# A change to a kernel

A Trainium2 kernel in raw Bass. Each change is traced through the code before it is run; then its result is given, and at the end why.

## The inputs

From the reference program:

~~~python
D_MODEL = 2048
BATCH = 1
SEQ = 256
DEPTH = 2
DEC_BATCH = 8
DEC_SEQ = 8
PAST_LEN = 2048
PAGE_SIZE = 128
N_META = 16
EPS = 1e-6
MLSTM_HEADS = 4
MLSTM_DV = D_MODEL // MLSTM_HEADS
MLSTM_DK = MLSTM_DV // 2
MLSTM_CHUNK = 64
QK_WIDTH = MLSTM_HEADS * MLSTM_DK
V_WIDTH = MLSTM_HEADS * MLSTM_DV
MLSTM_IN_WIDTH = 2 * QK_WIDTH + 2 * V_WIDTH + 2 * MLSTM_HEADS
POOL_WINDOWS = (2, 4, 8, 16)
POOL_GROUPS = len(POOL_WINDOWS)
POOL_GROUP_DIM = D_MODEL // POOL_GROUPS
POOL_PAD = max(POOL_WINDOWS) - 1
D_FF = (8 * D_MODEL // 3 + 127) // 128 * 128
CONV_WIDTH = 3
CONV_PAD = CONV_WIDTH - 1
N_MLSTM_LAYERS = (DEPTH + 1) // 2
N_POOL_LAYERS = DEPTH // 2
kernel_name = 'mlstm_pool_hybrid_decode_step'
~~~

The reference program's inputs, by name, type and shape:

~~~text
x_prompt: float32 [1, 256, 2048]
x_sample: float32 [8, 8, 2048]
state_mlstm_C: float32 [1, 8, 4, 256, 512]
state_mlstm_n: float32 [1, 8, 4, 256]
state_mlstm_m: float32 [1, 8, 4]
state_pool: float32 [1, 8, 15, 2048]
state_ffn_conv: float32 [2, 8, 2, 5504]
meta_tokens: float32 [16, 2048]
norm_mix: float32 [2, 2048]
norm_ffn: float32 [2, 2048]
norm_final: float32 [2048]
w_mlstm_in: float32 [1, 2048, 6152]
b_mlstm_gate: float32 [1, 8]
g_mlstm_out: float32 [1, 2048]
w_mlstm_out: float32 [1, 2048, 2048]
w_pool: float32 [1, 4, 512, 512]
pool_scale: float32 [1, 2048]
w_up: float32 [2, 2048, 11008]
conv_w: float32 [2, 3, 5504]
conv_b: float32 [2, 5504]
w_down: float32 [2, 5504, 2048]
~~~

## The kernel

This version passes the check below. Parts that the changes do not touch are left out, as marked.

~~~python
from contextlib import ExitStack
import concourse.bass as bass
from concourse import mybir
F32 = mybir.dt.float32
F32R = mybir.dt.float32r
ALU = mybir.AluOpType
ACT = mybir.ActivationFunctionType
P = 128
D = 2048
KT = D // P
META, SEQ = 16, 256
NP = META + SEQ
NB, NS = 8, 8
T = NP + NB * NS
H, DK, DV = 4, 256, 512
QK_W = H * DK
V_W = H * DV
EPS = 1e-6
F = 5504
FT = F // P
TOK = [(0, 128), (128, 128), (256, T - 256)]
TL = TOK[2][1]
PADW = 15
CW = 512
SLOTS = 4
X0, X1, X2, XW = 0, NP, NP + NP - 128, NP + NP - 128 + TL
SEQW = PADW + NS
UW = PADW + NP + NB * SEQW
GW = 2 + NP + NB * (2 + NS)
BIG = -1.0e38
C_HEAD = 3 * (KT // 2) + 4 * 2
C_FFN0 = H * C_HEAD
PASS_T = 8
N_PASS = FT // PASS_T
C_PASS = 4 * (KT // 2) + 4 * (PASS_T // 2)
TAIL_T = FT - N_PASS * PASS_T
C_TAIL = 2 * (KT // 2) + 4 * 2
C_POOL = C_FFN0 + N_PASS * C_PASS + C_TAIL
C_FFN1 = C_POOL + 4 * 2
HB = 2 * N_PASS + 1
C_END = C_FFN1 + N_PASS * C_PASS + C_TAIL
E_HEAD = 12 + 16
E_FFN0 = H * E_HEAD
E_PASS = 16 + 16
E_TAIL = 2 * TAIL_T + 16
E_POOL = E_FFN0 + N_PASS * E_PASS + E_TAIL
E_FFN1 = E_POOL + 16
E_END = E_FFN1 + N_PASS * E_PASS + E_TAIL
G0 = [0, META - 2]
A0 = [0, META]
class Chain:
    def __init__(self, eng, sem):
        self.eng, self.sem, self.base, self.n = eng, sem, 0, 0
    def __call__(self, ins):
        ins.then_inc(self.sem, 1)
        self.n += 1
        self.eng.wait_ge(self.sem, self.base + self.n)
    def mark(self, ins):
        ins.then_inc(self.sem, 1)
        self.n += 1
    def sync(self):
        self.eng.wait_ge(self.sem, self.base + self.n)
def wait_apart(eng, passed, semaphore, value):
    eng.wait_ge(semaphore, value)
    eng.sem_inc(passed, 1)
def program(nc, I, O):
    with ExitStack() as ctx:
        def sb(name, shape, dt=F32):
            return ctx.enter_context(nc.sbuf_tensor(name, shape, dt))
        def sem(name):
            return ctx.enter_context(nc.semaphore(name))
        bank = [ctx.enter_context(nc.psum_tensor(f"bank{i}", [P, 512], F32)) for i in range(8)]
        SA, SB = bank[0:4], bank[4:8]
        YB = [SA[2], SA[3], SA[0], SA[1]] + SB
        x = sb("x", [P, KT, T])
        xh = sb("xh", [P, KT, T], F32R)
        xl = sb("xl", [P, KT, T], F32R)
# ... lines 78 to 109 left out
        AREA = 15700
        area = sb("area", [P, AREA])
        def view(at, n, parts=P):
            assert at + n <= AREA
            return area[0:parts, at:at + n]
# ... lines 115 to 121 left out
        X = view(6528, XW)
# ... lines 123 to 127 left out
        WI = view(9216, NB * NS)
# ... lines 129 to 145 left out
        E = view(0, 4 * GW).rearrange("p (f t) -> p f t", t=GW)
# ... lines 147 to 155 left out
        U = view(7668, KT * UW).rearrange("p (f t) -> p f t", t=UW)
        Wa, Wb = (view(at, 2 * UW).rearrange("p (f t) -> p f t", t=UW) for at in (1920, 6644))
        PD = view(4224, 4 * T).rearrange("p (f t) -> p f t", t=T)
# ... lines 159 to 163 left out
        def seqs(ap, pad=0):
            return ap.rearrange("p (b s) -> p b s", s=NS + pad)[:, :, pad:]
# ... lines 166 to 174 left out
        st_sq, st_squ = sem("square_ready"), sem("square_used")
        xh_done, xl_done = sem("xh_done"), sem("xl_done")
        ssq_ready, rms_mm, rt_ready, r_ready = sem("ssq_ready"), sem("rms_mm"), sem("rt_ready"), sem("r_ready")
        wgg_ready, gates_mm = sem("wgg_ready"), sem("gates_mm")
# ... lines 179 to 190 left out
        cp_ready, cst_ready, cst_stored = sem("cp_ready"), sem("cst_ready"), sem("cst_stored")
        n_ready, n_read, nst_step = sem("n_ready"), sem("n_read"), sem("n_new")
        ss_done, z_ready, z_sqrt, hn_ready = sem("ss_done"), sem("z_ready"), sem("z_sqrt"), sem("hn_ready")
        ht_ready, hf_ready, hh_ready, hl_ready = sem("ht_ready"), sem("hf_ready"), sem("hh_ready"), sem("hl_ready")
        hb_landed = [sem(f"hb_landed{s}") for s in range(2)]
        hist_mm, hist_read, tail_mm, tail_read = sem("hist_mm"), sem("hist_read"), sem("tail_mm"), sem("tail_read")
        tail_stored = [sem(f"tail_stored{s}") for s in range(2)]
        tap0_ready, taps_ready, silu_ready = sem("tap0_ready"), sem("taps_ready"), sem("silu_ready")
        gx_ready, u_pads, u_ready = sem("gx_ready"), sem("u_pads"), sem("u_ready")
        in_pool, ph_mm, ph_read, pd_ready = sem("in_pool"), sem("ph_mm"), sem("ph_read"), sem("pd_ready")
        last_ready, hrow_ready = sem("last_ready"), sem("hrow_ready")
        pt_mm, pt_read = sem("pt_mm"), sem("pt_read")
        y_ready, y_mm, no_mm, no_read = sem("y_ready"), sem("y_mm"), sem("no_mm"), sem("no_read")
        y_read = [sem("y_read_scalar"), sem("y_read_vector")]
        stored, pool_stored = sem("stored"), sem("pool_stored")
        block = ctx.enter_context(nc.Block())
        w_in = I["w_mlstm_in"][0].rearrange("(k p) n -> p k n", p=P)
        w_out = I["w_mlstm_out"][0].rearrange("(k p) n -> p k n", p=P)
        w_pool = [I["w_pool"][0, g].rearrange("(k p) n -> p k n", p=P) for g in range(4)]
# ... lines 210 to 212 left out
        def _(sp):
            def chunk(c, k, parts):
                s = k % SLOTS
                if not (isinstance(c, int) and c + k < SLOTS):
                    sp.wait_ge(lo_done, c + (k - SLOTS + 1))
                for to, src in parts:
                    sp.dma_start(to(w_raw[:, s]), src).then_inc(raw_landed[s], 16)
            def by_row(w, k0, c0, n=CW):
                return [(lambda r, j=j: r[:, j, 0:n], w[:, bass.ds(k0 + j, 1), bass.ds(c0, n)].rearrange("p a n -> p (a n)"))
                        for j in range(2)]
            def one_row(w, k0, c0):
                return [(lambda r, j=j: r[:, 0, j * 256:j * 256 + 256],
                         w[:, bass.ds(k0, 1), bass.ds(c0 + j * 256, 256)].rearrange("p a n -> p (a n)"))
                        for j in range(2)]
# ... lines 227 to 250 left out
            def c_load(h, b):
                if not (isinstance(h, int) and h == 0 and b < 4):
                    sp.wait_ge(c_stored[b % 4], 32 * h + 16 * (b // 4))
                src = I["state_mlstm_C"][0, b].rearrange("h (k p) v -> p (h k) v", p=P)
                sp.dma_start(Cr[:, b % 4], src[:, bass.ds(2 * h, 2), :]).then_inc(c_landed[b % 4], 16)
            def head(h, c):
                for k in range(KT // 2):
                    chunk(c, k, [(lambda r, j=j: r[:, :, j * DK:(j + 1) * DK],
                                  w_in[:, 2 * k:2 * k + 2, bass.ds(j * QK_W + h * DK, DK)]) for j in range(2)])
                for blk in range(2):
                    if blk == 1:
                        if isinstance(h, int) and h == 0:
                            sp.wait_ge(gcol_mm, 1)
                        for b in range(4):
                            c_load(h, b)
                    for k in range(KT // 2):
                        chunk(c, 8 + 8 * blk + k, by_row(w_in, 2 * k, 2 * QK_W + blk * V_W + h * DV))
                for n in range(4):
                    for k in range(2):
                        chunk(c, 24 + 2 * n + k, by_row(w_out, h * 4 + 2 * k, n * CW))
                dst = O["C_sample"][0]
                for b in range(NB):
                    sp.wait_ge(c_updated, NB * h + b + 1)
                    sp.dma_start(dst[b].rearrange("h (k p) v -> p (h k) v", p=P)[:, bass.ds(2 * h, 2), :],
                                 Cr[:, b % 4]).then_inc(c_stored[b % 4], 16)
                    if 1 <= b <= 4:
                        c_load(h, b - 1 + 4)
            def ffn(i, c, j, nq, nt):
                def histories():
                    for q in range(nq):
                        if not isinstance(j, int) or j:
                            sp.wait_ge(hist_mm, i * HB + 2 * j + q - 1)
                        elif i == 0:
                            sp.wait_ge(hl_ready, 4 * H)
                        else:
                            sp.wait_ge(hist_mm, HB)
                        sp.dma_start(hb[:, q, 0:nt * P],
                                     I["state_ffn_conv"][i].rearrange("b r f -> (b r) f")[:, bass.ds((j * 8 + 4 * q) * P, nt * P)]
                                     ).then_inc(hb_landed[q], 16)
                k0 = 0
                for q in range(nq):
                    for a in range(2):
                        for k in range(KT // 2):
                            if (q, a, k) == (0, 0, SLOTS):
                                histories()
                            chunk(c, k0 + k, by_row(w_up[i], 2 * k, a * F + (j * 8 + 4 * q) * P, nt * P))
                        k0 += KT // 2
                kd = nq * nt
                for n in range(4):
                    if n == 2 and i == 0 and nt < 4:
                        sp.wait_ge(hl_ready, 4 * H + FT)
                        sp.dma_start(pbuf, I["state_pool"][0].rearrange("b r d -> (b r) d")).then_inc(in_pool, 16)
                    for k in range(0, kd, 2):
                        f = by_row if k + 1 < kd else one_row
                        chunk(c, k0, f(w_down[i], j * 8 + k, n * CW))
                        k0 += 1
# ... lines 307 to 339 left out
        def _(pe):
            def split_products(out, kt, s, j, m, xhk, xlk, first, last):
                wh, wl = w_hi[:, s, j, m:m + P], w_lo[:, s, j, m:m + P]
                pe.matmul(out, wh, xhk, start=first, stop=False)
                pe.matmul(out, wh, xlk, start=False, stop=False)
                return pe.matmul(out, wl, xhk, start=False, stop=last)
            def gemm(banks, c, k0, nkt, nt, xhi, xlo, c0, free=None, guard=None, fresh=None, amid=None):
                for i in range((nkt + 1) // 2):
                    if amid and i in amid:
                        amid[i]()
                    s = (k0 + i) % SLOTS
                    pe.wait_ge(lo_done, c + (k0 + i + 1))
                    if fresh:
                        fresh(2 * i)
                    for t in range(nt):
                        if i == 0 and free:
                            free(t)
                        if i == 0 and guard and t in guard:
                            pe.wait_ge(*guard[t])
                        for j in range(min(2, nkt - 2 * i)):
                            kt = 2 * i + j
                            mm_ = split_products(banks[t][:, c0:T], kt, s, j, t * P, xhi[:, kt, c0:T], xlo[:, kt, c0:T],
                                                 kt == 0, kt == nkt - 1)
                    mm_.then_inc(chunk_used, 1)
            def after(e):
                return lambda t: pe.wait_ge(evac, e + (t + 1))
            pe.wait_ge(consts, 1)
            for s, (t0, n) in enumerate(TOK):
# ... lines 368 to 396 left out
            def sum_squares(out, k):
                pe.wait_ge(ssq_ready, k)
                pe.matmul(out, ones[:, :], acc[:, :], start=True, stop=True).then_inc(rms_mm, 1)
            def head(h, c, e):
                first = isinstance(h, int)
                pe.wait_ge(xl_done, KT)
                def stabilisers():
                    if first:
                        pe.wait_ge(rows_ready, 1)
                        for s, (t0, n) in enumerate(TOK):
                            pe.transpose(SB[2][0:n, s * 8:s * 8 + 4], row[8][0:H, t0:t0 + n], ident[0:H, 0:H])
                            m_ = pe.transpose(SB[2][0:n, s * 8 + 4:s * 8 + 8], mtrow[:, t0:t0 + n], ident[0:H, 0:H])
                        m_.then_inc(gcol_mm, 1)
                    else:
                        pe.wait_ge(evac, e)
                    pe.wait_ge(mrow_ready, h + 1)
                    pe.matmul(SB[3][:, 0:T], ones[0:H, :], mm[:, :], start=True, stop=True).then_inc(mb_ready, 1)
# ... lines 414 to 419 left out
                def scores():
                    pe.wait_ge(evac, e + 4)
                    for s, (x0, t0, t1, n) in enumerate(((X0, 0, NP, P), (X1, P, NP, P), (X2, 2 * P, T, TL))):
                        for k in range(2):
                            m_ = pe.matmul(SA[0][0:n, x0:x0 + t1 - t0], qk[:, 2 + k, s * P:s * P + n], qk[:, k, t0:t1],
                                           start=(k == 0), stop=(k == 1))
                    m_.then_inc(s_ready, 1)
                    for k in range(2):
                        for s, (t0, n) in enumerate(TOK):
                            m_ = pe.transpose(SA[1 + k][0:n, s * P:(s + 1) * P], qk[:, 2 + k, t0:t0 + n], ident[:, :])
                    m_.then_inc(kt_ready, 1)
                def values():
                    pe.wait_ge(evac, e + 8)
                    pe.wait_ge(ps_ready, h + 1)
                    pe.wait_ge(ktok_ready, h + 1)
                    for f in range(4):
                        for s, (t0, n) in enumerate(TOK):
                            m_ = pe.transpose(SA[f][0:n, s * P:(s + 1) * P], v[:, f, t0:t0 + n], ident[:, :])
                        m_.then_inc(vt_ready, 1)
                gemm(SB, c, 8, KT, 4, xh, xl, 0, free=None if first else after(e - 4), guard=guard, amid={2: scores})
                gemm(SB, c, 16, KT, 4, xh, xl, 0, free=after(e + 4), amid={3: values})
                pe.wait_ge(vtok_v, h + 1)
                pe.wait_ge(vtok_a, h + 1)
# ... lines 443 to 479 left out
                def prompt_state(k):
                    pe.wait_ge(wkp_ready, h + 1)
                    pe.wait_ge(ss_done, 3 * h + 3)
                    pe.wait_ge(hn_ready, 3 * h + k + 1)
                    for s, (t0, n) in enumerate(TOK):
                        m_ = pe.matmul(SA[k][:, :], wkp[0:n, s, k * P:(k + 1) * P], vtok[0:n, s, :],
                                       start=(s == 0), stop=(s == 2))
                    m_.then_inc(cp_ready, 1)
# ... lines 488 to 500 left out
                    m_ = pe.matmul(out[:, 0:1], ktok[:, 1, k * P:(k + 1) * P], X[:, X2 - 1:X2], start=False, stop=True)
                m_.then_inc(n_ready, 1)
                guard = {0: (cst_ready, 2 * h + 1), 1: (cst_ready, 2 * h + 2), 3: (n_read, h + 1)}
                for n in range(4):
                    gemm((SA, SB)[n % 2], c, 24 + 2 * n, 4, 4, hh, hl, 0,
                         free=after(e + 4 + 4 * n) if n >= 2 else None, guard=guard if n == 0 else None,
                         fresh=(lambda kt: pe.wait_ge(hl_ready, 4 * h + (kt + 2))) if n == 0 else None)
            def ffn(i, c, e, j, nq, nt, amid_last=None):
                first = isinstance(j, int) and j == 0
                fresh = (lambda kt: pe.wait_ge(xl_done, (1 + 2 * i) * KT + kt + 2)) if first else None
                n_q = nq * nt
                eb = 0
                k0 = 0
                for q in range(nq):
                    hj = i * HB + 2 * j + q
                    def history():
                        pe.wait_ge(evac, e + eb)
                        if first and q == 0 and i == 1:
                            pe.wait_ge(pt_read, 8)
                        wait_apart(pe, pe_passed, hb_landed[q], 16 * (j + 1 + (i * (N_PASS + 1 - q))))
                        for t in range(nt):
                            m_ = pe.transpose(SB[2][:, t * 2 * NB:(t + 1) * 2 * NB], hb[:, q, t * P:(t + 1) * P],
                                              ident[0:2 * NB, 0:2 * NB])
                        m_.then_inc(hist_mm, 1)
                    amid = {4: history}
                    if first and q == 0 and i == 1:
                        amid = {1: lambda: pool_tails(0), 4: lambda: pool_tails(1), 6: history}
                    gemm(SA, c, k0, KT, nt, xh, xl, G0[i], free=after(e + (eb - 8)), fresh=fresh if q == 0 else None,
                         guard={2: (tail_read, hj)} if q == 1 else None, amid=amid)
                    k0 += KT // 2
                    if first and q == 0:
                        pe.wait_ge(evac, e)
                        sum_squares(SB[3][:, 0:T], (1, 3)[i])
                    guard = {2: (hist_read, hj + 1)}
                    if first and q == 0:
                        guard[3] = (rt_ready, (2, 4)[i])
                    gemm(SB, c, k0, KT, nt, xh, xl, A0[i], free=after(e + (eb - 4)), guard=guard,
                         amid={4: lambda: tails(q, nt, hj + 1)})
                    k0 += KT // 2
                    eb += 2 * nt
                hj = i * HB + 2 * j + nq
                for n in range(4):
                    if n == 0:
                        free = lambda t: pe.wait_ge(evac, e + (eb - nt))
                    elif n == 1:
                        free = lambda t: pe.wait_ge(evac, e + eb)
                    else:
                        free = after(e + (eb + 4 * n - 8))
                    gemm((SA, SB)[n % 2], c, k0, n_q, 4, hh, hl, A0[i], free=free, guard={2: (tail_read, hj)} if n == 0 else None,
                         fresh=(lambda kt: pe.wait_ge(hl_ready, 4 * H + i * FT + 8 * j + min(kt + 2, n_q))) if n == 0 else None,
                         amid={1: amid_last} if n == 3 and amid_last else None)
                    k0 += (n_q + 1) // 2
            def tails(q, nt, n):
                pe.wait_ge(last_ready, n)
                for t in range(nt):
                    m_ = pe.transpose(SA[2][0:2 * NB + 2, t * P:(t + 1) * P], last[:, q, t], ident[:, :])
                m_.then_inc(tail_mm, 1)
            def pool_history():
                pe.wait_ge(evac, E_POOL - 4)
                pe.wait_ge(in_pool, 16)
                for kt in range(KT):
                    m_ = pe.transpose(SA[kt // 4][:, (kt % 4) * 120:(kt % 4) * 120 + 120], pbuf[:, kt * P:(kt + 1) * P],
                                      ident[0:120, 0:120])
                m_.then_inc(ph_mm, 1)
            def pooling():
                pe.wait_ge(evac, E_POOL)
                sum_squares(SB[3][:, 0:T], 2)
                for g in range(4):
                    guard = [{t: (ph_read, 4) for t in range(4)}, {3: (rt_ready, 3)}, None, None][g]
                    gemm((SA, SB)[g % 2], C_POOL, 2 * g, 4, 4, xh[:, 4 * g:4 * g + 4], xl[:, 4 * g:4 * g + 4], 0,
                         free=after(E_POOL + 4 * g - 8) if g >= 2 else None, guard=guard,
                         fresh=lambda kt: pe.wait_ge(xl_done, 2 * KT + 4 * g + kt + 2))
            def pool_tails(samples):
                if samples:
                    pe.wait_ge(pt_read, 4)
                    pe.wait_ge(hrow_ready, KT)
                else:
                    pe.wait_ge(evac, E_POOL + 16)
                for kt in range(KT):
                    n, rows = (NB * PADW, hrow[:, kt]) if samples else (PADW, U[:, kt, NP:NP + PADW])
                    m_ = pe.transpose(SB[kt // 4][0:n, (kt % 4) * P:(kt % 4 + 1) * P], rows, ident[:, :])
                m_.then_inc(pt_mm, 1)
            def normalisers():
                pe.wait_ge(evac, E_END - 4)
                for k in range(2):
                    m_ = pe.transpose(SA[0][0:NB * H, k * P:(k + 1) * P], nT[:, k].rearrange("p b h -> p (b h)"), ident[:, :])
                m_.then_inc(no_mm, 1)
                for k in range(2):
                    m_ = pe.transpose(SA[1][0:H, k * P:(k + 1) * P], nP[:, k], ident[:, :])
                m_.then_inc(no_mm, 1)
# ... lines 591 to 627 left out
        def _(act):
            def hi(c, k):
                s = k % SLOTS
                if isinstance(c, int) and c + k >= C_END:
                    return
                act.wait_ge(raw_landed[s], c * 8 + 32 * (k // SLOTS + 1))
                if not (isinstance(c, int) and c + k < SLOTS):
                    act.wait_ge(chunk_used, c + (k - SLOTS + 1))
                nc.scalar.activation(w_hi[:, s], w_raw[:, s], ACT.Copy).then_inc(hi_done, 1)
            def his(c, k0, k1):
                for k in range(k0, k1):
                    hi(c, k)
            def hand_over(stage, n, chunks=None, root=None):
                e = (0, E_FFN0, E_POOL, E_FFN1, E_END)[stage] - 16
                gain = (0, 2, 1, 3, 4)[stage] * KT
# ... lines 643 to 663 left out
            def rms(ps, k):
                act.wait_ge(rms_mm, k)
                nc.scalar.activation(rt[:, :], ps[:, 0:T], ACT.Sqrt, bias=eps[:, :], scale=1.0 / D).then_inc(rt_ready, 1)
            def sqrt_table():
                nc.scalar.activation(warm[:, :], eps[:, :], ACT.Sqrt).then_inc(warmed, 1)
            his(0, 0, SLOTS)
            act.wait_ge(st_ev, 13)
            for kt in range(KT):
                nc.scalar.activation(xh[:, kt], x[:, kt], ACT.Copy, scale=par[:, kt:kt + 1]).then_inc(xh_done, 1)
                if kt >= 4:
                    act.wait_ge(st_squ, kt - 3)
# ... lines 675 to 681 left out
            def head(h, c, e):
                first = isinstance(h, int) and h == 0
                his(c, 4, 9)
                if first:
                    act.wait_ge(gcol_a, 1)
                    nc.scalar.activation(gcol[:, :, 1], gcol[:, :, 1], ACT.Exp, scale=-1.0).then_inc(gcol_em, 1)
                act.wait_ge(mb_read, h + 1)
                nc.scalar.activation(X, X, ACT.Exp)
                nc.scalar.activation(WI, WI, ACT.Exp).then_inc(x_exp, 1)
                his(c, 9, 14)
                act.wait_ge(kt_ready, h + 1)
                for k in range(2):
# ... lines 694 to 696 left out
                m_.then_inc(ktok_ready, 1)
                his(c, 14, 22)
                for f in range(2):
                    act.wait_ge(vt_ready, 4 * h + f + 1)
# ... lines 701 to 703 left out
                m_.then_inc(vtok_a, 1)
                his(c, 22, 23)
                act.wait_ge(vtok_a, h + 1)
                act.wait_ge(vtok_v, h + 1)
                nc.scalar.activation(vh[0:TL, :], vtok[0:TL, 2, :], ACT.Copy).then_inc(vh_ready, 1)
                def keys_high(b0, b1):
                    for b in range(b0, b1):
                        act.wait_ge(wkb_ready, NB * h + b + 1)
                        nc.scalar.activation(wkbh[0:TL, b % 2], wkb[0:TL, b % 2], ACT.Copy).then_inc(wkbh_ready, 1)
                keys_high(0, 2)
                his(c, 23, 28)
                act.wait_ge(evac, e + 12)
                nc.scalar.activation(o, o, ACT.Sigmoid).then_inc(sig_done, 1)
# ... lines 717 to 726 left out
                for k in range(2):
                    act.wait_ge(cp_ready, 2 * h + k + 1)
                    if not first:
                        act.wait_ge(cst_stored, 16 * h)
                    nc.scalar.activation(Cst[:, k], SA[k][:, :], ACT.Copy).then_inc(cst_ready, 1)
# ... lines 732 to 738 left out
                for n in range(4):
                    his(c, 28 + 2 * n, 30 + 2 * n)
                    if isinstance(h, int) and h == H - 1:
                        hand_over(1, n)
            def ffn(i, c, e, j, nq, nt):
                first = isinstance(j, int) and j == 0
                a0 = A0[i]
                eb = k0 = 0
                for q in range(nq):
                    hj = i * HB + 2 * j + q
                    pooled = i == 1 and first and q == 0
                    if pooled:
                        his(c, 4, 5)
                        act.wait_ge(pt_mm, 1)
                        act.wait_ge(hrow_ready, KT)
                        for n in range(4):
                            nc.scalar.activation(pstp[:, n * 512:(n + 1) * 512], SB[n][0:PADW, :], ACT.Copy).then_inc(pt_read, 1)
                        his(c, 5, 8)
                        act.wait_ge(pt_mm, 2)
                        for n in range(4):
                            nc.scalar.activation(psto[:, n * 512:(n + 1) * 512], SB[n][0:NB * PADW, :],
                                                 ACT.Copy).then_inc(pt_read, 1)
                        act.wait_ge(pt_read, 8)
                        act.dma_start(O["pool_prompt"][0, 0], pstp).then_inc(pool_stored, 16)
                        act.dma_start(O["pool_sample"][0].rearrange("b r d -> (b r) d"), psto).then_inc(pool_stored, 16)
                        his(c, 8, 10)
                    else:
                        his(c, k0 + 4, k0 + 8)
                    act.wait_ge(hist_mm, hj + 1)
                    if not (i == 0 and first and q == 0):
                        act.wait_ge(last_ready, hj)
                        act.wait_ge(taps_ready, i * FT + 8 * j + 4 * q)
                    else:
                        act.wait_ge(e_zero, 1)
                    nc.scalar.activation(E[:, 0:nt, 2 + NP:].rearrange("p f (b s) -> p f b s", s=NS + 2)[:, :, :, 0:2],
                                         SB[2][:, 0:nt * 2 * NB].rearrange("p (f b s) -> p f b s", b=NB, s=2),
                                         ACT.Copy).then_inc(hist_read, 1)
                    his(c, k0 + (10 if pooled else 8), k0 + 12)
                    if first and q == 0:
                        rms(SB[3], (1, 3)[i])
                    for t in range(nt):
                        act.wait_ge(evac, e + (eb + t + 1))
                        nc.scalar.activation(Tt[:, t, a0:GW - 2], E[:, t, a0 + 2:GW], ACT.Identity,
                                             bias=cp[:, 3, 4 * q + t:4 * q + t + 1],
                                             scale=cp[:, 2, 4 * q + t:4 * q + t + 1]).then_inc(tap0_ready, 1)
                    for t in range(nt):
                        act.wait_ge(taps_ready, i * FT + 8 * j + (4 * q + t + 1))
                        nc.scalar.activation(Tt[:, t, a0:GW - 2], Tt[:, t, a0:GW - 2], ACT.Silu).then_inc(silu_ready, 1)
                    his(c, k0 + 12, k0 + 16)
                    tails(i, j, q, nt, hj + 1)
                    his(c, k0 + 16, k0 + 19)
                    for t in range(nt):
                        act.wait_ge(evac, e + (eb + nt + t + 1))
# ... lines 792 to 796 left out
                if nt < 4:
                    if i == 0:
                        act.wait_ge(u_pads, 1)
                    for n in range(4):
                        if i == 0 and n == 3:
                            def root():
                                sqrt_table()
                                rms(SB[3], 2)
                            hand_over(2, n, lambda: his(c, k0 + 4 + n * nd, k0 + 4 + (n + 1) * nd), root)
                            continue
                        his(c, k0 + 4 + n * nd, k0 + 4 + (n + 1) * nd)
                        hand_over((2, 4)[i], n)
                        if i == 1 and n == 2:
# ... lines 810 to 812 left out
                else:
                    his(c, k0 + 4, k0 + 4 + 4 * nd)
            def tails(i, j, q, nt, n):
                act.wait_ge(tail_mm, n)
                if not (i == 0 and isinstance(j, int) and j == 0):
                    act.wait_ge(tail_stored[q], 32 * (j + i * (N_PASS + 1 - q)))
                nc.scalar.activation(tst[:, q, 0:nt * P], SA[2][0:2 * NB + 2, 0:nt * P], ACT.Copy).then_inc(tail_read, 1)
                act.wait_ge(tail_read, n)
                cols = bass.ds((j * 8 + 4 * q) * P, nt * P)
                act.dma_start(O["conv_prompt"][i, 0][:, cols], tst[0:2, q, 0:nt * P]).then_inc(tail_stored[q], 16)
                act.dma_start(O["conv_sample"][i].rearrange("b r f -> (b r) f")[:, cols],
                              tst[2:2 * NB + 2, q, 0:nt * P]).then_inc(tail_stored[q], 16)
            def pooling():
# ... lines 826 to 830 left out
                for g in range(4):
                    for t in range(4):
                        act.wait_ge(pd_ready, 2 * g + t // 2 + 1)
                        nc.scalar.activation(xh[:, 4 * g + t], PD[:, t], ACT.Copy).then_inc(xh_done, 1)
                    if g:
                        his(C_POOL, 2 + 2 * g, 4 + 2 * g)
                for n in range(4):
                    if n == 2:
                        his(C_POOL, 10, 12)
                    hand_over(3, n)
            head(0, 0, 0)
# ... lines 842 to 864 left out
        def _(dve):
            step = Chain(dve, dve_step)
            V = nc.vector
            def lo(c, k):
                s = k % SLOTS
                if isinstance(c, int) and c + k >= C_END:
                    return
                dve.wait_ge(hi_done, c + (k + 1))
                V.tensor_tensor(w_lo[:, s], w_raw[:, s], w_hi[:, s].bitcast(F32), ALU.subtract).then_inc(lo_done, 1)
            def los(c, k0, k1):
                for k in range(k0, k1):
                    lo(c, k)
            def x_low(stage, gain, c0, k0, k1):
                for kt in range(k0, k1):
                    dve.wait_ge(xh_done, stage * KT + kt + 1)
                    V.scalar_tensor_tensor(xl[:, kt, c0:], x[:, kt, c0:], par[:, gain * KT + kt:gain * KT + kt + 1],
                                           xh[:, kt, c0:].bitcast(F32), ALU.mult, ALU.subtract).then_inc(xl_done, 1)
            def inv_rms(k):
                dve.wait_ge(rt_ready, k)
                V.reciprocal(rbc[:, :], rt[:, :]).then_inc(r_ready, 1)
                dve.wait_ge(r_ready, k)
            def add_to_x(banks, n, c0):
                for t in range(4):
                    V.tensor_tensor(x[:, 4 * n + t, c0:], banks[t][:, c0:T], x[:, 4 * n + t, c0:], ALU.add).then_inc(evac, 1)
# ... lines 889 to 924 left out
            def head(h, c, e):
                first = isinstance(h, int) and h == 0
                if not first:
                    dve.wait_ge(mb_ready, h)
                V.tensor_scalar(mm[:, :], mrow[:, :], negeye[:, bass.ds(h, 1)], None, ALU.mult).then_inc(mrow_ready, 1)
                los(c, 4, 9)
                if first:
# ... lines 932 to 980 left out
                dve.wait_ge(vh_ready, h + 1)
                V.tensor_tensor(vl[0:TL, :], vtok[0:TL, 2, :], vh[0:TL, :].bitcast(F32), ALU.subtract).then_inc(vl_ready, 1)
                los(c, 24, 27)
                dve.wait_ge(chunk_used, c + 24)
# ... lines 985 to 995 left out
                def new_states(b0, b1):
                    for b in range(b0, b1):
                        dve.wait_ge(cnew_ready, NB * h + b + 1)
                        for k in range(2):
                            m_ = V.scalar_tensor_tensor(Cr[:, b % 4, k], Cr[:, b % 4, k], WI[:, NS * b + NS - 1:NS * b + NS],
                                                        SB[2 * (b % 2) + k][:, :], ALU.mult, ALU.add)
                        m_.then_inc(c_updated, 1)
# ... lines 1003 to 1008 left out
                for s, (t0, n) in enumerate(TOK):
                    V.tensor_scalar(hn[0:n, s], SA[s][0:n, :], stat[0:n, 7, s:s + 1], None, ALU.mult).then_inc(hn_ready, 1)
                new_states(NB - 1, NB)
                dve.wait_ge(ht_ready, h + 1)
# ... lines 1013 to 1015 left out
                for f in range(4):
                    dve.wait_ge(hh_ready, 4 * h + f + 1)
                    V.tensor_tensor(hl[:, f], hf[:, f], hh[:, f].bitcast(F32), ALU.subtract).then_inc(hl_ready, 1)
                dve.wait_ge(n_ready, h + 1)
                for k in range(2):
# ... lines 1021 to 1033 left out
            def qmb(k):
                return qm[:, k].rearrange("p (b s) -> p b s", s=TL + NS)[:, :, META:META + NS]
            def ffn(i, c, e, j, nq, nt):
                first = isinstance(j, int) and j == 0
                a0, g0 = A0[i], G0[i]
                eb = k0 = 0
                V.tensor_copy(cp[:, :, 0:nq * nt], cpar[:, i, :, bass.ds(8 * j, nq * nt)])
                for q in range(nq):
                    los(c, k0 + 4, k0 + 11)
                    if first and q == 0:
                        inv_rms((2, 4)[i])
                    dve.wait_ge(chunk_used, c + (k0 + 8))
                    if not (i == 0 and first and q == 0):
                        dve.wait_ge(last_ready, i * HB + 2 * j + q)
                    if i == 1 and first and q == 0:
                        dve.wait_ge(pt_mm, 2)
                    for t in range(nt):
                        V.tensor_tensor(E[:, t, 2 + g0:2 + NP], SA[t][:, g0:NP], rbc[:, g0:NP], ALU.mult)
                        V.tensor_tensor(seqs(E[:, t, 2 + NP:], 2), seqs(SA[t][:, NP:T]), seqs(rbc[:, NP:T]), ALU.mult).then_inc(evac, 1)
                    lo(c, k0 + 11)
                    dve.wait_ge(hist_read, i * HB + 2 * j + q + 1)
                    for t in range(nt):
                        f = 4 * q + t
                        dve.wait_ge(tap0_ready, i * FT + 8 * j + (f + 1))
                        step(V.scalar_tensor_tensor(Tt[:, t, a0:GW - 2], E[:, t, a0 + 1:GW - 1], cp[:, 1, f:f + 1],
                                                    Tt[:, t, a0:GW - 2], ALU.mult, ALU.add))
                        V.scalar_tensor_tensor(Tt[:, t, a0:GW - 2], E[:, t, a0:GW - 2], cp[:, 0, f:f + 1],
                                               Tt[:, t, a0:GW - 2], ALU.mult, ALU.add).then_inc(taps_ready, 1)
                    for t in range(nt):
                        dve.wait_ge(silu_ready, i * FT + 8 * j + (4 * q + t + 1))
                        V.tensor_tensor(Sp[:, t, a0:NP], Tt[:, t, a0:NP], rbc[:, a0:NP], ALU.mult)
                        m_ = V.tensor_tensor(seqs(Sp[:, t, NP:T]),
                                             Tt[:, t, 2 + NP:].rearrange("p (b s) -> p b s", s=NS + 2)[:, :, 0:NS],
                                             seqs(rbc[:, NP:T]), ALU.mult)
                        step.mark(m_)
                    los(c, k0 + 12, k0 + 19)
                    dve.wait_ge(chunk_used, c + (k0 + 16))
                    step.sync()
                    for t in range(nt):
                        V.tensor_tensor(fh[:, t, a0:], SB[t][:, a0:T], Sp[:, t, a0:], ALU.mult).then_inc(evac, 1)
                    for t in range(nt):
                        dve.wait_ge(hh_ready, 4 * H + i * FT + 8 * j + (4 * q + t + 1))
                        V.tensor_tensor(hl[:, 4 * q + t, a0:], fh[:, t, a0:], hh[:, 4 * q + t, a0:].bitcast(F32),
                                        ALU.subtract).then_inc(hl_ready, 1)
                    lo(c, k0 + 19)
                    k0 += KT
                    eb += 2 * nt
                nd = (nq * nt + 1) // 2
                for n in range(4):
                    early = nd - 1 if nt == 4 else 0
                    los(c, k0 + 4, k0 + 4 + early)
                    dve.wait_ge(chunk_used, c + (k0 + nd))
                    add_to_x((SA, SB)[n % 2], n, a0)
                    los(c, k0 + 4 + early, k0 + 4 + nd)
                    k0 += nd
            def pooling():
                inv_rms(3)
                def out(g):
                    los(C_POOL, 4 + 2 * g, 6 + 2 * g)
                    dve.wait_ge(chunk_used, C_POOL + 2 * g + 2)
                    for t in range(4):
                        f = 4 * g + t
                        V.scalar_tensor_tensor(x[:, f], (SA, SB)[g % 2][t][:, 0:T], par[:, 6 * KT + f:6 * KT + f + 1], x[:, f],
                                               ALU.mult, ALU.add).then_inc(evac, 1)
                def prompt(ap):
                    return ap[:, :, PADW:PADW + NP]
                def samples(ap):
                    return ap[:, :, PADW + NP:].rearrange("p f (b s) -> p f b s", s=SEQW)[:, :, :, PADW:]
                dve.wait_ge(tail_stored[0], 32 * (N_PASS + 1))
                dve.wait_ge(tail_stored[1], 32 * N_PASS)
                for p in range(KT // 2):
                    g = p // 2
                    w = 2 << g
                    u = U[:, 2 * p:2 * p + 2]
                    pd = PD[:, p % 2 * 2:p % 2 * 2 + 2]
                    if p == 0:
                        dve.wait_ge(gx_ready, 2)
# ... lines 1111 to 1115 left out
                        dve.wait_ge(u_ready, p)
                    dve.wait_ge(ph_read, g + 1)
                    src, n, at = u, 1, 0
                    while n < w:
                        at += n
                        to = (Wa, Wb)[n in (2, 8)]
                        step(V.tensor_tensor(to[:, :, at:], src[:, :, at:], src[:, :, at - n:UW - n], ALU.add))
                        src, n = to, 2 * n
                    if p >= 2:
                        dve.wait_ge(xl_done, 2 * KT + 2 * p - 2)
                    step.mark(V.scalar_tensor_tensor(pd[:, :, 0:NP], prompt(src), 1.0 / w, prompt(u), ALU.mult, ALU.subtract))
                    for t in range(2):
                        V.scalar_tensor_tensor(seqs(pd[:, t, NP:]), seqs(src[:, t, PADW + NP:], PADW), 1.0 / w,
                                               seqs(u[:, t, PADW + NP:], PADW), ALU.mult, ALU.subtract)
                    step.sync()
                    few = pd[:, :, 0:w - 1]
                    step(V.tensor_tensor(few, prompt(src)[:, :, 0:w - 1], rc[:, 0:w - 1].unsqueeze(1).to_broadcast([P, 2, w - 1]),
                                         ALU.mult))
                    V.tensor_tensor(few, few, prompt(u)[:, :, 0:w - 1], ALU.subtract).then_inc(pd_ready, 1)
                    if g and p % 2:
                        out(g - 1)
                out(3)
            step.base, step.n, before = 0, step.n, step.n
            head(0, 0, 0)
            per, step.n = step.n - before, before
            with dve.Fori(1, H - 1) as h:
                step.base = h * per
                head(h, h * C_HEAD, h * E_HEAD)
            step.base, step.n = (H - 1) * per, before
            head(H - 1, (H - 1) * C_HEAD, (H - 1) * E_HEAD)
            dve.wait_ge(hl_ready, 4 * H)
            V.memset(E[:, :, 0:2], 0.0).then_inc(e_zero, 1)
            for i, c, e in ((0, C_FFN0, E_FFN0), (1, C_FFN1, E_FFN1)):
                if i == 1:
                    x_low(3, 3, G0[1], 0, KT)
                before, base = step.n, step.base
                ffn(i, c, e, 0, 2, 4)
                per, step.n = step.n - before, before
                with dve.Fori(1, N_PASS) as j:
                    step.base = j * per + base
                    ffn(i, c + j * C_PASS, e + j * E_PASS, j, 2, 4)
                step.base = (N_PASS - 1) * per + base
                ffn(i, c + N_PASS * C_PASS, e + N_PASS * E_PASS, N_PASS, 1, TAIL_T)
                if i == 0:
# ... lines 1160 to 1164 left out
            for i in range(1, 12, 2):
                s, q = i % 3, i // 3
                n = NB * NS if s == 2 else P
                dve.wait_ge(y_mm, i + 1)
                V.tensor_scalar(ytok[0:n, s, q * 512:(q + 1) * 512], YB[i % 8][0:n, :], stat[0:n, 6, s:s + 1], None,
                                ALU.mult).then_inc(y_read[1], 1)
        @block.gpsimd
        def _(pool):
            step = Chain(pool, pool_step)
            G = nc.gpsimd
# ... lines 1175 to 1203 left out
            def sum_of_squares(k):
                pool.wait_ge(rms_mm, k - 1) if k > 1 else None
                for kt in range(KT):
                    pool.wait_ge(st_sq, k * KT + kt + 1)
                    if kt:
                        pool.wait_ge(st_squ, k * KT + kt)
                        m_ = G.tensor_tensor(acc[:, :], acc[:, :], sqf[:, kt % 4], ALU.add)
                    else:
                        m_ = G.tensor_copy(acc[:, :], sqf[:, 0])
                    m_.then_inc(st_squ, 1)
                pool.wait_ge(st_squ, k * KT + KT)
                pool.sem_inc(ssq_ready, 1)
            def head(h):
                first = isinstance(h, int)
                pool.wait_ge(pm_ready, h + 1)
                pool.wait_ge(ktok_ready, h + 1)
                for b in range(NB):
                    if not (first and b < 2):
                        wait_apart(pool, pool_passed, cnew_ready, NB * h + b - 1)
                    col = X2 + META + NS * b + NS - 1
                    G.tensor_scalar(wkb[0:TL, b % 2], ktok[0:TL, 2], X[0:TL, col:col + 1], None, ALU.mult).then_inc(wkb_ready, 1)
                    wait_apart(pool, pool_passed, wkbh_ready, NB * h + b + 1)
                    G.tensor_tensor(wkbl[0:TL, b % 2], wkb[0:TL, b % 2], wkbh[0:TL, b % 2].bitcast(F32),
                                    ALU.subtract).then_inc(wkbl_ready, 1)
                    if b == 1:
                        G.tensor_scalar(wkp[:, 0], ktok[:, 0], X[:, X1 - 1:X1], None, ALU.mult)
                        G.tensor_scalar(wkp[:, 1], ktok[:, 1], X[:, X2 - 1:X2], None, ALU.mult)
                        G.tensor_scalar(wkp[0:TL, 2], ktok[0:TL, 2], X[0:TL, X2 + META - 1:X2 + META], None,
                                        ALU.mult).then_inc(wkp_ready, 1)
            head(0)
            with pool.Fori(1, H) as h:
                head(h)
            def last_rows(i, e, j, nq, nt):
                for q in range(nq):
                    n = i * HB + 2 * j + q
                    if not (isinstance(j, int) and j == 0):
                        pool.wait_ge(tail_mm, n - 1)
                    elif i:
                        pool.wait_ge(tail_mm, HB)
                    for t in range(nt):
                        wait_apart(pool, pool_passed, evac, e + (2 * nt * q + t + 1))
                        m_ = G.tensor_copy(last[:, q, t].rearrange("p (b s) -> p b s", s=2),
                                           E[:, t, NP - NS:].rearrange("p (b s) -> p b s", s=NS + 2)[:, :, NS:])
                    m_.then_inc(last_ready, 1)
# ... lines 1248 to 1252 left out
            for i, e in ((0, E_FFN0), (1, E_FFN1)):
# ... lines 1254 to 1257 left out
                if i == 0:
                    sum_of_squares(2)
                    pool.wait_ge(r_ready, 3)
                    def times_r(p):
                        u = U[:, 2 * p:2 * p + 2]
                        pool.wait_ge(gx_ready, 2 * p + 2)
                        G.tensor_tensor(u[:, :, PADW:PADW + NP], u[:, :, PADW:PADW + NP],
                                        rbc[:, 0:NP].unsqueeze(1).to_broadcast([P, 2, NP]), ALU.mult)
                        own = u[:, :, PADW + NP:].rearrange("p f (b s) -> p f b s", s=SEQW)[:, :, :, PADW:]
                        G.tensor_tensor(own, own, seqs(rbc[:, NP:]).unsqueeze(1).to_broadcast([P, 2, NB, NS]),
                                        ALU.mult).then_inc(u_ready, 1)
                    times_r(1)
                    for p in range(KT // 2):
                        if p + 2 < KT // 2:
                            times_r(p + 2)
                        for kt in range(2 * p, 2 * p + 2):
                            pool.wait_ge(xh_done, 2 * KT + kt + 1)
                            G.tensor_tensor(xl[:, kt], PD[:, kt % 4], xh[:, kt].bitcast(F32), ALU.subtract).then_inc(xl_done, 1)
                        G.tensor_copy(hrow[:, 2 * p:2 * p + 2].rearrange("p f (b s) -> p f b s", s=PADW),
                                      U[:, 2 * p:2 * p + 2, PADW + NP:].rearrange("p f (b s) -> p f b s", s=SEQW)[:, :, :, NS:]
                                      ).then_inc(hrow_ready, 2)
                    sum_of_squares(3)
            sum_of_squares(4)
INPUTS = ["x_prompt", "x_sample", "state_mlstm_C", "state_mlstm_n", "state_mlstm_m", "state_pool", "state_ffn_conv",
          "meta_tokens", "norm_mix", "norm_ffn", "norm_final", "w_mlstm_in", "b_mlstm_gate", "g_mlstm_out",
          "w_mlstm_out", "w_pool", "pool_scale", "w_up", "conv_w", "conv_b", "w_down"]
OUTPUTS = [("y_prompt", (1, SEQ, D)), ("y_sample", (NB, NS, D)), ("C_prompt", (1, 1, H, DK, DV)), ("n_prompt", (1, 1, H, DK)),
# ... lines 1285 to 1287 left out
def kernel(**inputs):
# ... lines 1289 to 1292 left out
    arrays, I, O = {}, {}, {}
    for name in INPUTS:
        a = np.ascontiguousarray(inputs[name])
        arrays[f"in_{name}"] = a
        I[name] = nc.dram_tensor(f"in_{name}", a.shape, mybir.dt.from_np(a.dtype), kind="ExternalInput").ap()
    for name, shape in OUTPUTS:
        O[name] = nc.dram_tensor(f"out_{name}", shape, F32, kind="ExternalOutput").ap()
# ... lines 1300 to 1303 left out
~~~

## The check

Each version is built for the chip and then run in the instruction-level simulator with its race detector on. The run must end, and the outputs must be finite and agree with the reference within bounds. A version can fail by a data race, a semaphore race, a deadlock, NaN or inf, wrong values, a read of memory that it has not written, or a refusal by the build. The simulator fills memory that was never written with NaN and refuses most reads of bytes that still belong to an earlier tile.

## Change 1, to the kernel above

~~~diff
--- before.py
+++ after.py
@@ -1134,7 +1134,9 @@
                     V.tensor_tensor(few, few, prompt(u)[:, :, 0:w - 1], ALU.subtract).then_inc(pd_ready, 1)
                     if g and p % 2:
                         out(g - 1)
+                x_low(3, 3, G0[1], 0, KT // 2)
                 out(3)
+                x_low(3, 3, G0[1], KT // 2, KT)
             step.base, step.n, before = 0, step.n, step.n
             head(0, 0, 0)
             per, step.n = step.n - before, before
@@ -1146,8 +1148,6 @@
             dve.wait_ge(hl_ready, 4 * H)
             V.memset(E[:, :, 0:2], 0.0).then_inc(e_zero, 1)
             for i, c, e in ((0, C_FFN0, E_FFN0), (1, C_FFN1, E_FFN1)):
-                if i == 1:
-                    x_low(3, 3, G0[1], 0, KT)
                 before, base = step.n, step.base
                 ffn(i, c, e, 0, 2, 4)
                 per, step.n = step.n - before, before
~~~

### Trace

1. The diff, hunk by hunk.
   - Hunk 1: inside the vector queue's `pooling()`, `x_low(3, 3, G0[1], 0, KT // 2)` goes before `out(3)`, and `x_low(3, 3, G0[1], KT // 2, KT)` goes after it. They read `xh`, `x` and `par`, write `xl[:, 0:8]` then `xl[:, 8:16]`, wait on `xh_done` and increment `xl_done`.
   - Hunk 2: the `i == 1` call over `0..KT` is removed. Its waits were `xh_done` 49 to 64, and they move with the calls. No space, shape or name changes.

2. Operand legality and bytes: 16 calls remain, with `c0 = G0[1] = 14` and gain 3 unchanged. They are the same SBUF operands on the same engine.

3. Does the first half read finished `x` and `xh`? `x_low` waits `xh_done` >= 3*16+kt+1, which is 49..56. The scalar queue supplies these from `hand_over(3, 0)` and `hand_over(3, 1)`, whose body is partly left out; its base `e = E_FFN1 - 16 = E_POOL` points at the evacuations of `out(0)` and `out(1)`. Both calls precede the new code, because `out(g-1)` runs at p=3, 5 and 7. Nothing after p=7 rewrites `x[:, 0:8]`: `out(2)` touches tiles 8..11.

4. Is `xl[:, 0:8]` still being read by TensorE? Pool gemm g reads `xl[:, 4*g:4*g+4]`. `out(1)` waits `chunk_used` C_POOL+4, which covers gemms 0 and 1. The stage-2 writes of tiles 0..7 precede those matmuls through their `fresh` waits, so the overwrite is ordered. For the second half, `out(3)` waits C_POOL+8, which covers all four gemms.

5. Could the early wait deadlock? Scalar reaches `hand_over(3, 0)` after all stage-2 copies, which need `pd_ready` 8; vector has given that by p=7. `his(C_POOL, 10, 12)` stands at n==2, after `hand_over(3, 1)`. Gemm 3 uses chunks C_POOL+6 and +7, split by `out(1)`'s `los(C_POOL, 6, 8)`. Nothing printed needs `out(3)` before `xh_done` 56; squares for later tiles need only `sum_of_squares(3)`, which follows the GpSimd p loop. No cycle shows.

6. Who increments `xl_done` now? Stage 2 comes from GpSimd: `G.tensor_tensor(xl[:, kt], PD[:, kt % 4], xh[:, kt]...)...then_inc(xl_done, 1)`, taking the value from 32 to 48. Stage 3 comes from vector, 48 to 64. The waits are absolute counts, so stage 3 must start after 48. In the old placement `out(3)` came first; its `chunk_used` C_POOL+8 wait follows gemm 3, whose last `fresh` wait is 2*16+12+2+2 = 48. That put every GpSimd increment before any vector one.

7. Does the new placement keep that order? The last wait before the first half is `out(2)`'s `chunk_used` C_POOL+6, so gemm 2 is done. Gemm 2 waited for 2*16+8+2+2 = 44 only. The increments for tiles 12..15 (45..48) are not covered. The vector wait `xl_done` 2*KT+2p-2 at p=7 also gives just 44.

8. Does `xh_done` 49 cover them? Scalar's copy for tile 15 makes it 48, and `hand_over(3, 0)` follows on the scalar queue. GpSimd waits on the same 48 before it subtracts tile 15, and it also has an `hrow` copy between tiles 13 and 14. No printed wait on scalar makes tile 0 of stage 3 follow GpSimd's subtraction. The Trainium skill says engines run in parallel and synchronize only through semaphores.

9. Could squares supply the order? The opening loop lets four squares run ahead of `st_squ`, so with four `sqf` slots tiles 0..3 can pass without `sum_of_squares(3)`. If `hand_over` keeps that spacing, only later tiles are tied to the GpSimd p loop.

10. The reader with numbers: gemm 3 waits 46 for its first pair and 48 for its second. With GpSimd at 44, two vector increments for tiles 0 and 1 reach 46 while `xl[:, 12]` is unwritten for stage 2; four reach 48. With GpSimd at 46, two vector increments meet the 48 wait in place of tiles 14 and 15. TensorE could then read a stale low part.

11. Second half: it starts after `chunk_used` C_POOL+8, so it adds no new mixing; ffn waits for at least 3*16+2 = 50 and reads stage 3 in order.

12. Weighing: data movement through `x` and `xh` closes, and no cycle shows. The fault is that gemm 3's waits at 46 and 48 on `xl_done` can be met by two engines' increments in either order. A data race on `xl[:, 12:16]` is its consequence on some schedules. The forecast is a semaphore race; what could overturn it is an unseen wait in `hand_over`.

Verdict before the run: it fails with a semaphore race (chance of passing: 11 in 100).

### Result

The version failed with a semaphore race.

~~~text
SemaphoreRace: DVE (I-15936) increments semaphore 125:xl_done from 48 to 49 and is not ordered after PE (I-8231)'s wait for it >= 46, which can be met by Pool (I-17146) (incremented it to 45), Pool (I-17148) (incremented it to 46) and also by Pool (I-17146) (incremented it to 45) and this update: on hardware the wait may pass after either.
~~~

## Trying a fix

Step 12, resting on steps 7 and 10, found this: PE's wait for `xl_done` >= 46 counts Pool's 45 and 46, but DVE's 48-to-49 increment is ordered after neither. DVE must wait for all 48 counts before its first `x_low`.

~~~diff
--- before.py
+++ after.py
@@ -1135,4 +1135,5 @@
                     if g and p % 2:
                         out(g - 1)
+                dve.wait_ge(xl_done, 3 * KT)
                 x_low(3, 3, G0[1], 0, KT // 2)
                 out(3)
~~~

Waiting for 3 * KT = 48 orders all vector increments of stage 3 after every GpSimd increment, so the waits at 46 and 48 cannot be met by a mix. GpSimd reaches 48 from `pd_ready` 8 and `xh_done` 48, needing nothing from `out(3)`, so no cycle shows. No count moves, and both halves are covered. The remaining risk is a dependence in the left-out `hand_over` lines, which looks small. Chance of passing: 90 in 100.

The patched version passed the check.

The run confirms that waiting for 48 before the first `x_low` closes the reported race, and that no deadlock or second fault follows in the simulator; the patched version was not run on a chip. The patch cures the fault and keeps both moved calls. The word "must" before the patch is too strict: vector increments ordered after gemm 3's wait for 48 would be safe too, as they were in the passing kernel. It gives up any overlap of vector's first `x_low` half with GpSimd's remaining `xl` subtractions, but not the overlap with gemm 3 that the change opened.

## Why change 1 failed

The deciding rule comes from the message: a wait for a count must not be met by one set of increments or another. An increment that the wait does not count is safe if it is ordered after the wait, or after the increments that the wait counts.

In the passing kernel `out(3)` waited for `chunk_used` C_POOL+8, behind gemm 3's own last wait, so the first case held.

The result on a chip could be wrong (not run): with Pool late, TensorE could read `xl[:, 13]` before its stage-2 write. The Trainium skill says engines synchronize only through semaphores.

The trace in hindsight. The forecast was right, and by the real cause. Step 7 decided it, and step 10 names the waits at risk. The doubt in steps 8, 9 and 12 about the left-out `hand_over` is settled for the first vector increment only: no unseen wait orders it. Steps 3 and 9 rested partly on that left-out body. The data race on `xl[:, 12:16]` in step 12 is the same fault's consequence, not shown by the message; in the patched version vector starts its increments only after all those tiles are written, so gemm 3's waits again stand for GpSimd's writes.

To carry over. When work of one engine is moved earlier and it raises a semaphore that another engine also raises, check that the waits ahead of it cover every remaining wait on the other engine's counts, or all the increments that those waits count, down to the last gemm's values.
